# A change to a kernel

A Trainium2 kernel in raw Bass. Each change is traced through the code before it is run; then its result is given, and at the end why.

## The inputs

From the reference program:

~~~python
D_MODEL = 1024
BATCH = 1
SEQ = 512
DEPTH = 1
GRID_W = 64
CTX_LEN = 256
MIX_WIDTH = D_MODEL // 2
HEAD_DIM = 64
GQA_HEADS = MIX_WIDTH // HEAD_DIM
GQA_KV_HEADS = GQA_HEADS // 4
NA_HEADS = MIX_WIDTH // HEAD_DIM
NA_WIN_ROWS = 8
NA_WIN_COLS = 16
FOURIER_WIDTH = MIX_WIDTH
FOURIER_GROUPS = 4
FOURIER_GROUP_DIM = FOURIER_WIDTH // FOURIER_GROUPS
CONV_WIDTH = MIX_WIDTH
CONV_KERNEL = 31
N_BRANCHES = 4
N_EXPERTS = 16
N_EXPERT_GROUPS = 4
EXPERTS_PER_GROUP = N_EXPERTS // N_EXPERT_GROUPS
TOP_K = 2
EXPERT_FF = D_MODEL // 2
Q_BLOCK = 128
ROPE_THETA = 10000.0
EPS = 1e-6
ATTN_SCALE = HEAD_DIM ** -0.5
GQA_Q_WIDTH = GQA_HEADS * HEAD_DIM
GQA_KV_WIDTH = GQA_KV_HEADS * HEAD_DIM
NA_WIDTH = NA_HEADS * HEAD_DIM
PROJ_SIZES = (GQA_Q_WIDTH, GQA_KV_WIDTH, GQA_KV_WIDTH, NA_WIDTH, NA_WIDTH, NA_WIDTH,
              FOURIER_WIDTH, 2 * CONV_WIDTH, N_BRANCHES * D_MODEL)
PROJ_SPLITS = tuple(int(v) for v in np.cumsum(PROJ_SIZES)[:-1])
DEPTH_2 = 2
RET_HEADS = 4
def setup_inputs(seed=0):
    out = dict(first_inputs(seed))
    for name, value in second_inputs(seed + 1).items():
        if name != "x":
            out[name + "_2"] = value
    return out
def setup_inputs(seed=0):
    import zlib
    import numpy as np
    out = dict(_drawn_inputs(seed))
    spreads = {}
    factors = {'norm1_g': 3.274,
     'q_norm_g': 8.0,
     'k_norm_g': 8.0,
     'na_rpb': 8.0,
     'conv_b': 3.572,
     'conv_norm_g': 5.69,
     'attn_norm_w_2': 2.677,
     'ret_norm_w_2': 6.888,
     'dsa_kv_norm_w_2': 8.0,
     'final_norm_w_2': 2.669}
    for name, (base, spread) in spreads.items():
        noise = np.random.default_rng([zlib.crc32(name.encode()), seed]).standard_normal(out[name].shape)
        drawn = base * np.exp(spread * noise) if base else spread * noise
        out[name] = jnp.asarray(drawn.astype(out[name].dtype))
    for name, factor in factors.items():
        out[name] = (out[name] * factor).astype(out[name].dtype)
    return out
~~~

## The kernel

This version passes the check below. Parts that the changes do not touch are left out, as marked.

~~~python
from contextlib import ExitStack
import concourse.bass as bass
from concourse import mybir
import numpy as np
F32 = mybir.dt.float32
F32R = mybir.dt.float32r
I32 = mybir.dt.int32
ALU = mybir.AluOpType
ACT = mybir.ActivationFunctionType
AX = mybir.AxisListType
P = 128
D = 1024
S = 512
C = 256
HD = 64
NK = D // P
NT = S // P
NC = C // P
UN = 512
UK = UN // P
# ... lines 21 to 27 stand in the diff
FF = 4096
NHEADS = 16
KEYS = S + C
# ... lines 31 to 33 left out
WIN = 127
# ... lines 35 to 42 left out
V_BMOD, V_N1, V_N2, V_ATT, V_MLP, V_CB, V_CG, V_C, V_CC, V_ALL = 0, 48, 56, 64, 80, 96, 100, 104, 112, 120
# ... lines 44 to 47 left out
    def at(self, name, k=1):
# ... lines 49 to 53 left out
    def next(self, name, k=1):
        v = self.at(name, k)
        self.skip(name, k)
        return v
    def skip(self, name, k=1):
        self.n[name] = self.n.get(name, 0) + k
# ... lines 60 to 62 left out
        before = dict(self.n)
# ... lines 64 to 74 left out
        self.nc, self.ctx = nc, ctx
# ... lines 76 to 91 left out
def program(nc, t, out, turns, only_first=False):
    ctx = ExitStack()
    with ctx:
        def sb(name, shape, dt=F32):
            return ctx.enter_context(nc.sbuf_tensor(name, shape, dt))
        def flat(ap):
            return ap.rearrange("p a b -> p (a b)")
        sems = Sems(nc, ctx)
        X = sb("X", [P, NT, D])
        BIG = sb("BIG", [P, NT * D])
        hH, hL = sb("hH", [P, NK, S], F32R), sb("hL", [P, NK, S], F32R)
        aH, aL = sb("aH", [P, UK, S], F32R), sb("aL", [P, UK, S], F32R)
        W = [sb(f"W{i}", [P, UK, UN]) for i in range(2)]
        WH = [sb(f"WH{i}", [P, UK, UN], F32R) for i in range(2)]
        WL = [sb(f"WL{i}", [P, UK, UN], F32R) for i in range(2)]
        ST = [sb(f"ST{i}", [P, UK, S]) for i in range(2)]
        G = sb("G", [P, NK, S])
        Z = sb("Z", [P, 4, S + 2 * PADT])
        F = sb("F", [P, 2, 512])
        AT = sb("AT", [P, 3 * KEYS])
        QS = [sb(f"QS{i}", [P, S]) for i in range(2)]
        KS = [sb(f"KS{i}", [P, KEYS]) for i in range(2)]
        VS = [sb(f"VS{i}", [P, KEYS // P, HD]) for i in range(2)]
        ES = [sb(f"ES{i}", [P, 14, 64]) for i in range(2)]
        VT = sb("VT", [P, V_ALL])
        MODP = sb("MODP", [P, 52, 2])
        MOD = MODP[:, 4:52, :]
        CF = sb("CF", [P, 2, NK, 2])
# ... lines 120 to 122 left out
        IDN = sb("IDN", [P, P])
        MSK = sb("MSK", [P, 64])
        CM = sb("CM", [P, P])
        RNW = sb("RNW", [P, 256])
        RB = sb("RB", [P, NEXP])
        WR2 = sb("WR2", [P, NK, 2 * NEXP], F32R)
        WRH, WRL = WR2[:, :, 0:NEXP], WR2[:, :, NEXP:2 * NEXP]
        GATE = sb("GATE", [P, NT, NEXP])
        SM = sb("SM", [P, 4, 32])
        MXA, MXB, NM, DEN, RD = (sb(n, [P, 2]) for n in ("MXA", "MXB", "NM", "DEN", "RD"))
# ... lines 133 to 136 left out
        BKP = ctx.enter_context(nc.psum_tensor("BKP", [P, 2048], F32))
        BK = [BKP[:, i * 512:(i + 1) * 512] for i in range(4)]
        SC = ctx.enter_context(nc.psum_tensor("SCP", [P, 1024], F32))
        TP = ctx.enter_context(nc.psum_tensor("TPP", [P, 1024], F32))
        OB = [BK[0][:, 0:HD], BK[1][:, 0:HD]]
        OT = [BK[0][s * HD:(s + 1) * HD, :] for s in range(2)]
        SCS = [SC[:, :], BKP[:, 1024:2048]]
# ... lines 144 to 148 left out
        rpb_d = nc.dram_tensor("rpb_scratch", (8 * 15, 64, WIN), F32).ap()
        h2_d = nc.dram_tensor("h2_scratch", (S, D), F32).ap()
        yk_d = nc.dram_tensor("yk_scratch", (2 * S, D), F32).ap()
        XN = BIG[:].rearrange("p (t d) -> p t d", t=NT)
        BV = BIG[:].rearrange("p (k s) -> p k s", k=NK)
        cH = flat(aH[:]).rearrange("p (k s) -> p k s", k=NK)
        cL = flat(aL[:]).rearrange("p (k s) -> p k s", k=NK)
        CTX = [flat(ST[i][:])[:, 0:D] for i in range(2)]
        CTN = flat(G[:])[:, 0:2 * D].rearrange("p (t d) -> p t d", t=2)
# ... lines 158 to 164 left out
        SB = [AT[:, 2 * KEYS:3 * KEYS], flat(W[1][:, 2:4, :])[:, 0:KEYS]]
# ... lines 166 to 168 left out
        DENS, RDS = (F[:, 1, c * 8:c * 8 + 8].rearrange("p (s t) -> p s t", s=2) for c in range(2))
        TINY = F[:, 1, 16:17]
        RDW = [AT[:, c:c + 256].rearrange("p (t s c) -> p t s c", t=2, s=2) for c in (512, 1280)]
        WO2 = [BK[3], SC[:, 512:1024]]
        WOR = [ST[0][:], ST[1][:], G[:, 4:8, :], G[:, 0:4, :]]
        WOH = [[aH[:], aL[:], aH[:], WH[l][:]] for l in range(2)]
        WOL = [[WL[l][:], WL[1 - l][:], WL[l][:], aL[:]] for l in range(2)]
        TB = [TP[:, 0:512], TP[:, 512:1024], SC[:, 0:512], SC[:, 512:1024]]
        YF = F[:, 0, :]
# ... lines 178 to 184 stand in the diff
        CWR = F[0:NTAP, 1, :]
        WR = Z[:, 0, 0:NK * NEXP].rearrange("p (k e) -> p k e", k=NK)
        RPB = Z[0:120, 1, 0:WIN]
        RC = flat(ES[1][:])[:, 0:256].rearrange("p (t d) -> p t d", t=NT)
        RS = flat(ES[1][:])[:, 256:512].rearrange("p (t d) -> p t d", t=NT)
        GQ, GK = flat(ES[1][:])[:, 512:576], flat(ES[1][:])[:, 576:640]
        KNW = flat(ES[1][:])[:, 512:640]
        ONE = AT[:, 1024:1152]
        CVM, CVR, CVW = AT[:, 0:512], AT[:, 512:1024], AT[:, 1152:1664]
# ... lines 194 to 202 left out
        CU, CT = G[:, 0:4, :], G[:, 4:8, :]
# ... lines 204 to 211 left out
        IX = [SEL[:, tt, 0:(tt + 1) * P] for tt in range(NT)]
# ... lines 213 to 228 left out
        YT = [XN[:, 2 + b, :] for b in range(2)]
# ... lines 230 to 245 left out
        BANKS = [f"bank_free{j}" for j in range(4)]
        @block.sync
        def _(sp):
            T = Tally(sp, turns, "sp", {})
            slot = [0]
            def unit(src, n=UN, paused=False):
                s = slot[0]
                slot[0] ^= 1
                sp.wait_ge(sems["w_lo"], T.next("w_lo"))
                if paused:
                    sp.sem_inc(sems["paused"], 1)
                sp.dma_start(W[s][:, :, 0:n], src.rearrange("(k p) n -> p k n", p=P)).then_inc(sems[f"w_landed{s}"], 16)
            def blk(w, col, n=UN, paused=False):
                for r in range(2):
                    unit(w[r * UN:(r + 1) * UN, bass.ds(col, n)], n, paused)
            def load(dst, src, name):
                sp.dma_start(dst, src).then_inc(sems[name], 16)
            def row(ap, n):
                return ap.rearrange("(o n) -> o n", o=1).to_broadcast([P, n])
# ... lines 265 to 275 left out
            load(VR[V_CC:V_ALL, :], rows(t["c_ctx"]), "vec_landed")
# ... lines 277 to 329 stand in the diff
            def next_gates(u, col):
                sp.wait_ge(sems["side_lo"], T.next("side_lo", 4))
                sp.sem_inc(sems["paused"], 1)
                gate_unit(u, col)
# ... lines 334 to 408 left out
            def mixed_heads(wo):
# ... lines 410 to 447 left out
                sp.wait_ge(sems["head_o"], T.next("head_o", 2))
# ... lines 449 to 454 stand in the diff
            def na_bias(h, s):
                for rr in range(2):
                    src = bass.AP(rpb_d.tensor, h * (15 * 64 * WIN) + ((1 - rr) * 64 * WIN + 63),
# ... lines 458 to 557 left out
            pool.memset(RPB, 0.0).then_inc(sems["rpb_zero"], 1)
# ... lines 559 to 637 left out
        def _(pe):
# ... lines 639 to 662 left out
                    mm.then_inc(sems["gemm_done"], 4 // nj)
# ... lines 664 to 668 left out
            def blk(act, form, n=UN, nj=4, ready=None):
                unit(act, 0, form, n, True, False, nj, ready)
                unit(act, 4, form, n, False, True, nj, ready)
            def turn(name, src, nt, nk):
                for k in range(nk):
                    if k >= 2:
                        pe.wait_ge(sems[name + "_free"], T.next(name + "_free"))
                    for i in range(nt):
                        c0 = (k % 2) * 512 + i * P
                        mm = pe.transpose(TP[:, c0:c0 + P], src(i, k), IDN[:])
                    mm.then_inc(sems[name + "_tr"], 1)
                pe.wait_ge(sems[name + "_free"], T.next(name + "_free", min(2, nk)))
            def normed_blk():
# ... lines 682 to 684 left out
                    mm.then_inc(sems["norm_tr"], 1)
                def rest(j):
                    if j == 0:
                        for k in range(4, NK):
                            turned(k)
                pe.wait_ge(sems["norm_xn"], T.next("norm_xn", NT))
# ... lines 691 to 694 left out
            cols_of = lambda v: (lambda i, k: v[:, i, k * P:(k + 1) * P])
# ... lines 696 to 702 left out
            def mod_column(i):
                pe.wait_ge(sems["bank_free0"], T.next("bank_free0"))
                pe.wait_ge(sems["mod_out"], i)
                for j in range(4):
# ... lines 707 to 714 stand in the diff
                    pe.wait_ge(sems["bank_free0"], T.at("bank_free0"))
                for k in range(UK):
                    for wp in (WH, WL):
# ... lines 718 to 723 left out
            mod_column(NMOD - 1)
            T.skip("bank_free0", -1)
# ... lines 726 to 735 stand in the diff
            blk(h, "T", ready="norm_lo")
# ... lines 737 to 741 left out
            pe.wait_ge(sems["tm_ready"], T.next("tm_ready"))
# ... lines 743 to 748 stand in the diff
                for part in range(2):
                    for k in range(4):
                        mm = pe.matmul(SC[:, part * 512:(part + 1) * 512], TM[:, k, g * P:(g + 1) * P],
# ... lines 752 to 756 left out
                for part in range(2):
                    mm = pe.matmul(TP[:, 0:512], DG[:, part * P:(part + 1) * P], F[:, part, :],
                                   start=part == 0, stop=part == 1)
# ... lines 760 to 766 stand in the diff
                if n % 4 == 0:
# ... lines 768 to 776 left out
            def attend(count, loads, keys, PTB, read, beside=None):
                chunks = lambda n: range(0, keys(n % NT), 512)
                def scores(n):
# ... lines 780 to 783 left out
                    for c0 in range(0, nk, 512):
                        c1 = min(nk, c0 + 512)
                        dst = SCS[n % 2][:, c0:c1]
                        pe.matmul(dst, QX[s][:, tt * P:(tt + 1) * P], KX[s][:, c0:c1], start=True, stop=False,
                                  skip_group_check=True)
                        mm = pe.matmul(dst, QX[s][:, tt * P:(tt + 1) * P], KL[s][:, c0:c1], start=False, stop=True,
                                       skip_group_check=True)
# ... lines 791 to 877 left out
                    mm.then_inc(sems["norm_tr"], 1)
# ... lines 879 to 896 left out
                        pe.wait_ge(sems["norm_lo"], T.next("norm_lo", 2))
# ... lines 898 to 968 left out
            pe.wait_ge(sems["norm_xn"], T.next("norm_xn", NT))
            pe.wait_ge(sems["bc_gb"], T.next("bc_gb"))
            pe.wait_ge(sems["wr_lo"], T.next("wr_lo"))
            def routed(k):
                pe.wait_ge(sems["norm_lo"], T.next("norm_lo"))
# ... lines 974 to 980 left out
                    pe.wait_ge(sems["norm_free"], T.next("norm_free"))
# ... lines 982 to 984 left out
                mm.then_inc(sems["norm_tr"], 1)
                if k >= 2:
                    routed(k - 2)
            pe.wait_ge(sems["norm_free"], T.next("norm_free", 2))
# ... lines 989 to 1038 left out
                    mm.then_inc(sems["gemm_done"], 4)
# ... lines 1040 to 1074 left out
                    def go(j):
                        index()
                        if j == 3 and IXTURNS[u] == 5:
                            index()
# ... lines 1079 to 1156 left out
        def _(act):
# ... lines 1158 to 1160 left out
            def hi(raw=None):
                s = slot[0]
                slot[0] ^= 1
                act.wait_ge(sems[f"w_landed{s}"], T.next(f"w_landed{s}", 16))
                act.wait_ge(sems["gemm_done"], T.next("gemm_done:w", 4))
                act.activation(WH[s][:], W[s][:] if raw is None else raw, ACT.Copy).then_inc(sems["w_hi"], 1)
            def unit(evac=None, more=True):
                if more:
                    hi()
                T.skip("gemm_done:out", 4)
                if evac is not None:
                    T.skip("gemm_done:out", -4)
                    evac()
                    T.skip("gemm_done:out", 4)
            def blk(evac=None, more=True):
                unit()
                unit(evac, more)
                for b in BANKS:
                    T.skip(b)
            def out(j, nj=4):
                act.wait_ge(sems["gemm_done"], T.at("gemm_done:out", (j + 1) * (4 // nj)))
            def copies(dst, cols=UN, nj=4, ready=None, each=None):
                def go():
                    for j in range(nj):
                        out(j, nj)
                        if each:
                            each(j)
                        act.activation(dst(j), BK[j][:, 0:cols], ACT.Copy).then_inc(sems[BANKS[j]], 1)
                    for j in range(nj, 4):
                        act.sem_inc(sems[BANKS[j]], 1)
                    if ready:
                        act.wait_ge(sems[BANKS[nj - 1]], T.at(BANKS[nj - 1]))
                        act.sem_inc(sems[ready], 1)
                return go
# ... lines 1195 to 1201 left out
            def sink(name, nk, dst, w=S):
                for k in range(nk):
                    act.wait_ge(sems[name + "_tr"], T.next(name + "_tr"))
                    act.activation(dst(k), TP[:, (k % 2) * 512:(k % 2) * 512 + w], ACT.Copy).then_inc(
                        sems[name + "_free"], 1)
                act.wait_ge(sems[name + "_free"], T.next(name + "_free", nk))
            def split(name, nk, dst, w=S):
                T.skip(name + "_tr", nk)
# ... lines 1210 to 1215 stand in the diff
                    act.activation(dst[:, k, :], TB[k % 4], ACT.Copy, scale=scale(k)).then_inc(sems["norm_hi"], 1)
            def half_square(i, hf, ready):
                act.wait_ge(sems[ready], T.next(ready))
                cols = slice(hf * UN, (hf + 1) * UN)
                act.activation(XN[:, i, cols], X[:, i, cols], ACT.Square, scale=1.0 / 32,
                               accum_out=SM[:, hf, i:i + 1]).then_inc(sems["norm_ss"], 1)
            def tile_square(i, ready):
                act.wait_ge(sems[ready], T.next(ready))
                for hf in range(2):
                    cols = slice(hf * UN, (hf + 1) * UN)
                    act.activation(XN[:, i, cols], X[:, i, cols], ACT.Square, scale=1.0 / 32,
                                   accum_out=SM[:, hf, i:i + 1]).then_inc(sems["norm_ss"], 1)
            def squares(name, src, nt, ready=None):
                for i in range(nt):
                    if ready:
                        act.wait_ge(sems[ready], T.next(ready))
                    act.activation((CTN if nt == NC else XN)[:, i, :], src(i), ACT.Square, accum_out=SM[:, 0, i:i + 1]).then_inc(
                        sems[name + "_ss"], 1)
                    act.wait_ge(sems[name + "_ss"], T.next(name + "_ss"))
# ... lines 1235 to 1262 stand in the diff
                norms_in(i)
                for m in (2 * i + 2, 2 * i + 3):
                    if m < 2 * NMOD:
# ... lines 1266 to 1269 left out
                T.skip("bank_free0")
# ... lines 1271 to 1281 stand in the diff
                act.activation(vt[:, 0:nt, :], TM[:, 0:nt, P:256], ACT.Copy).then_inc(sems["act_self"], 1)
# ... lines 1283 to 1292 left out
            act.sem_inc(sems["st_filled1"], 1)
# ... lines 1294 to 1373 left out
            def mixed_attention(l):
# ... lines 1375 to 1387 left out
                        act.wait_ge(sems["norm_tr"], T.next("norm_tr"))
                        act.activation(hH[:, n - 2, :], WO2[n - 2], ACT.Copy).then_inc(sems["norm_hi"], 1)
# ... lines 1390 to 1395 left out
                        act.wait_ge(sems[["side_landed0", "side_landed1", "side_back0", "side_back1"][u]], T.next(["side_landed0", "side_landed1", "side_back0", "side_back1"][u], 16))
# ... lines 1397 to 1419 left out
                    body(i, i == 0, i == 5)
# ... lines 1421 to 1426 stand in the diff
            attend(8, lambda tt: KEYS, True, PTB_1, gates, True)
            hi(G[:, 4:8, :])
            def skip_banks():
                for b in BANKS:
                    T.skip(b)
# ... lines 1432 to 1464 left out
                act.activation(hH[:, k, :], BV[:, k, :], ACT.Copy).then_inc(sems["norm_hi"], 1)
# ... lines 1466 to 1492 left out
                        act.wait_ge(sems["gemm_done"], free + 4)
                    if m > 2:
                        act.wait_ge(sems["gemm_done"], done + 4 * (m - 2))
# ... lines 1496 to 1502 left out
                    act.wait_ge(sems["gemm_done"], done + 4 * (UNIT_AT[n + 1, 5] + 1))
# ... lines 1504 to 1523 left out
                        act.wait_ge(sems["gemm_done"], done + 4 * (UNIT_AT[n, 3] + 1))
# ... lines 1525 to 1537 left out
                    sems["norm_ss"], 1)
                if i + 2 < NT:
                    weighted(i + 2)
                act.wait_ge(sems["norm_ss"], T.next("norm_ss"))
                act.wait_ge(sems["x4"], T.next("x4"))
                act.activation(Y2[:, i, :], XN[:, i, :], ACT.Square, scale=1.0 / 32, accum_out=SM[:, 1, i:i + 1]).then_inc(
                    sems["norm_ss"], 1)
                T.skip("norm_ss")
            act.wait_ge(sems["norm_rd"], T.next("norm_rd"))
# ... lines 1547 to 1560 left out
                    def go(j):
                        relu()
                        if j == 3 and IXTURNS[u] == 5:
                            relu()
# ... lines 1565 to 1581 left out
                    act.sem_inc(sems["st_filled1"], 1)
# ... lines 1583 to 1590 left out
                    def go():
                        for j in range(4):
                            indexed(u)(j)
# ... lines 1594 to 1673 left out
        def _(v):
# ... lines 1675 to 1679 left out
            def link(ins):
                ins.then_inc(sems[link_sem], 1)
                v.wait_ge(sems[link_sem], T.next(link_sem))
            def lo(raw=None):
                s = slot[0]
                slot[0] ^= 1
                v.wait_ge(sems["w_hi"], T.next("w_hi"))
                v.tensor_tensor(WL[s][:], W[s][:] if raw is None else raw, WH[s][:].bitcast(F32), ALU.subtract).then_inc(
                    sems["w_lo"], 1)
                T.skip("w_lo")
            def unit(evac=None, more=True):
                if more:
                    lo()
                if evac is not None:
                    evac()
                T.skip("gemm_done:out", 4)
            def blk(evac=None, more=True):
                unit()
                unit(evac, more)
                skip_banks()
            def skip_banks():
                for b in BANKS:
                    T.skip(b)
            def out(j):
                v.wait_ge(sems["gemm_done"], T.at("gemm_done:out", j + 1))
# ... lines 1705 to 1715 left out
            def normed(name, src, dst, nt):
                stats(src, name, nt, D)
# ... lines 1718 to 1729 stand in the diff
                    src = TP[:, (k % 2) * 512:(k % 2) * 512 + w]
                    if scale is None:
                        ins = v.tensor_copy(F[:, k % 2, 0:w], src)
                    elif bias is None:
                        ins = v.tensor_scalar(F[:, k % 2, 0:w], src, scale(k), None, ALU.mult)
                    else:
                        ins = v.tensor_scalar(F[:, k % 2, 0:w], src, scale(k), bias(k), ALU.mult, ALU.add)
# ... lines 1737 to 1744 stand in the diff
                link(v.tensor_scalar(m, SM[:, 0, i:i + 1], SM[:, 1, i:i + 1], EPS, ALU.add, ALU.add))
                v.tensor_scalar(half, m, -0.5, None, ALU.mult)
# ... lines 1747 to 1751 left out
            def tile_norm(i, count):
                y = root(i, "norm", count)
                v.tensor_scalar(XN[:, i, :], X[:, i, :], y, None, ALU.mult).then_inc(sems["norm_xn"], 1)
                T.skip("norm_xn")
            def split_direct(nk, H, L, scale):
                for k in range(nk):
                    v.wait_ge(sems["norm_hi"], T.next("norm_hi"))
                    v.scalar_tensor_tensor(L[:, k, :], TB[k % 4], scale(k), H[:, k, :].bitcast(F32), ALU.mult,
                                           ALU.subtract).then_inc(sems["norm_lo"], 1)
                T.skip("norm_tr", nk)
                v.wait_ge(sems["norm_lo"], T.next("norm_lo", nk))
# ... lines 1763 to 1782 left out
            v.sem_inc(sems["gemm_done"], 8)
# ... lines 1784 to 1788 left out
            for m in range(2):
                ins = v.tensor_copy(CF[:, 1, :, m], TP[:, V_C + 8 * m:V_C + 8 * m + 8])
# ... lines 1791 to 1793 left out
            link(v.tensor_tensor(CF[:, 0, :, :], CF[:, 0, :, :], CF[:, 1, :, :], ALU.mult))
            v.sem_inc(sems["cs_val"], 1)
# ... lines 1796 to 1820 stand in the diff
                norms_in(i)
                for m in (2 * i + 2, 2 * i + 3):
                    if m < 2 * NMOD:
                        mod_lo(m)
                v.wait_ge(sems["mod_col"], T.next("mod_col"))
# ... lines 1826 to 1846 stand in the diff
            unit()
            skip_banks()
# ... lines 1849 to 1851 left out
            v.wait_ge(sems["tm_in"], T.next("tm_in"))
# ... lines 1853 to 1860 stand in the diff
                    v.tensor_tensor(Z[:, j, PADT:PADT + S], BK[j], CT[:, j, :], ALU.mult).then_inc(sems[BANKS[j]], 1)
                v.wait_ge(sems[BANKS[3]], T.at(BANKS[3]))
            v.wait_ge(sems["rpb_stored"], T.at("rpb_stored", 16 * 8))
            link(v.memset(Z[:], 0.0))
            blk(conv_in, False)
            def attend(count, keys, bias, put_out, load_incs, other=None, beside=None):
                def remainders(s):
# ... lines 1868 to 1871 left out
                    v.tensor_tensor(KL[s][:, 0:nk], KS[s][:, 0:nk], KX[s][:, 0:nk].bitcast(F32),
                                    ALU.subtract).then_inc(sems["head_lo"], 1)
                def top(n, bias):
# ... lines 1875 to 1879 left out
                    if bias is None:
                        ins = v.tensor_reduce(NM[:, c:c + 1], SCS[c][:, 0:nk], AX.X, ALU.max, negate=True)
                    else:
                        v.sem_inc(sems["paused"], 1)
                        ins = bias(n // NT, n % NT, SCS[c], SB[c], NM[:, c:c + 1])
# ... lines 1885 to 1929 left out
                def go(i, s):
                    v.tensor_copy(ST[b][s * HD:(s + 1) * HD, bass.ds(i, 1), :].rearrange("p a q -> p (a q)"),
                                  OT[s]).then_inc(sems["head_oe"], 1)
# ... lines 1933 to 1940 left out
                def go(i, n):
                    if n < 4 or j0 == 0 or not (isinstance(i, int) and i == 3):
                        gate_lo(1 - n // 4, n % 4)
                    if isinstance(i, int) and i * 2 * NT + n == NTAP:
                        return
                    at = n if isinstance(i, int) and i == 0 else i * (2 * NT) + n
                    for j in (j0, j0 + 1):
                        x, w = Z[:, j, bass.ds(at, S)], CW[:, j, bass.ds(at, 1)]
                        if isinstance(i, int) and i == 0 and n == 0:
                            ins = v.tensor_scalar(CU[:, j, :], x, w, None, ALU.mult)
                        else:
                            ins = v.scalar_tensor_tensor(CU[:, j, :], x, w, CU[:, j, :], ALU.mult, ALU.add)
                    link(ins)
# ... lines 1954 to 1997 left out
                        v.wait_ge(sems["norm_hi"], T.next("norm_hi"))
                        v.tensor_tensor(hL[:, n - 2, :], WO2[n - 2], hH[:, n - 2, :].bitcast(F32), ALU.subtract).then_inc(
                            sems["norm_lo"], 1)
# ... lines 2001 to 2094 left out
                def go():
                    v.wait_ge(sems["act_ready"], 2 * i + hb + 1)
                    for j in range(4):
                        dst = BV[:, hb * 4 + j, :] if i == 0 else F[:, j % 2, :]
                        out(j)
                        v.tensor_tensor(dst, BK[j], GTS[hb][:, j, :], ALU.mult).then_inc(sems[BANKS[j]], 1)
                        if i:
                            v.wait_ge(sems[BANKS[j]], T.at(BANKS[j]))
                            link(v.tensor_tensor(BV[:, hb * 4 + j, :], BV[:, hb * 4 + j, :], F[:, j % 2, :], ALU.add))
                    v.wait_ge(sems[BANKS[3]], T.at(BANKS[3]))
                    v.sem_inc(sems["side_used"], 1)
# ... lines 2106 to 2130 left out
                v.wait_ge(sems["norm_hi"], T.next("norm_hi"))
                v.tensor_tensor(hL[:, k, :], BV[:, k, :], hH[:, k, :].bitcast(F32), ALU.subtract).then_inc(sems["norm_lo"], 1)
# ... lines 2133 to 2138 left out
            v.wait_ge(sems["x_landed"], 16 * 2 * NT)
# ... lines 2140 to 2159 left out
                def go():
                    for j in range(4):
                        xs = X[:, j, hb * UN:(hb + 1) * UN]
                        out(j)
                        v.tensor_tensor(F[:, j % 2, :], BK[j], GB[:, hb * UN:(hb + 1) * UN], ALU.mult).then_inc(
                            sems[BANKS[j]], 1)
                        v.wait_ge(sems[BANKS[j]], T.at(BANKS[j]))
                        link(v.tensor_tensor(xs, xs, F[:, j % 2, :], ALU.add))
                        v.sem_inc(sems["x2"], 1)
                        if hb and j:
                            tile_norm(j - 1, 5 if j == 1 else 1)
                    if hb:
                        tile_norm(3, 1)
# ... lines 2173 to 2176 left out
            v.wait_ge(sems["norm_lo"], T.next("norm_lo", NK))
            v.wait_ge(sems["norm_xn"], T.at("norm_xn", 0))
# ... lines 2179 to 2286 left out
                def rest(j):
                    v.wait_ge(sems["hid_hi"], T.next("hid_hi"))
                    v.tensor_tensor(aL[:, j, :], F[:, j % 2, :], aH[:, j, :].bitcast(F32), ALU.subtract).then_inc(
                        sems["hid_lo"], 1)
                def go():
                    for j in range(4):
                        out(j)
                        if j >= 2:
                            v.wait_ge(sems["hid_lo"], T.next("hid_lo"))
                        make(F[:, j % 2, :], j).then_inc(sems[BANKS[j]], 1)
                        if j:
                            rest(j - 1)
                    rest(3)
                    v.wait_ge(sems["hid_lo"], T.next("hid_lo", 2))
# ... lines 2301 to 2355 left out
            v.wait_ge(sems["norm_ss"], T.next("norm_ss", 2 * NT))
# ... lines 2357 to 2359 left out
            v.sem_inc(sems["norm_rd"], 1)
# ... lines 2361 to 2370 left out
                v.tensor_scalar(XN[:, i, :], XN[:, i, :], SM[:, 2, 4 + i:5 + i], None, ALU.mult).then_inc(sems["norm_xn"], 1)
            v.wait_ge(sems["norm_xn"], T.next("norm_xn", NT))
# ... lines 2373 to 2538 left out
    col = np.arange(64)
# ... lines 2540 to 2560 left out
        "k_ropec": tiles(np.repeat(np.cos(ang), 2, -1)),
        "k_ropes": tiles(np.repeat(np.sin(ang), 2, -1) * sign),
# ... lines 2563 to 2585 left out
    for _ in range(2):
# ... lines 2587 to 2593 left out
~~~

## The check

Each version is built for the chip and then run in the instruction-level simulator with its race detector on. The run must end, and the outputs must be finite and agree with the reference within bounds. A version can fail by a data race, a semaphore race, a deadlock, NaN or inf, wrong values, a read of memory that it has not written, or a refusal by the build. The simulator fills memory that was never written with NaN and refuses most reads of bytes that still belong to an earlier tile.

## Change 1, to the kernel above

~~~diff
--- before.py
+++ after.py
@@ -21,7 +21,8 @@
 SCALE = HD ** -0.5
 EPS = 1e-6
 NEG = -1.0e30
-NMOD = 12
+NMOD = 4
+NLATE = 8
 NTAP = 31
 PADT = NTAP // 2
 NEXP = 16
@@ -178,7 +179,13 @@
         QX = [flat(WH[s][:])[:, 0:S] for s in range(2)]
         KX = [flat(WH[s][:])[:, S:S + KEYS] for s in range(2)]
         KL = [flat(WH[s][:])[:, S + KEYS:S + 2 * KEYS] for s in range(2)]
-        MW = [W[0][:], W[1][:], G[:, 4:8, :], AT[:, 0:UK * UN].rearrange("p (k n) -> p k n", k=UK)]
+        MW = [W[0][:], W[1][:], G[:, 4:8, :], AT[:, 0:UK * UN].rearrange("p (k n) -> p k n", k=UK),
+              BV[:, 0:4, :], BV[:, 4:8, :]]
+        MW_AT = [0, 1, 2, 3, 4, 5, 2, 3]
+        MW_SEM = ["w_landed0", "w_landed1", "w_landed2", "w_landed3", "side_landed0", "side_landed1"]
+        LATE = [X[:, 2 * u:2 * u + 2, :].rearrange("p t (h c) -> p (t h) c", h=2) for u in range(2)]
+        LSUM = [QS[0][:], QS[1][:], KS[0][:, 0:512], KS[1][:, 0:512]] + [G[:, i, :] for i in range(4)]
+        ONES = MODP[:, 0:2, :].rearrange("p a b -> p (a b)")
         GB, GF = AT[:, 0:D], AT[:, D:2 * D]
         DG = AT[:, 2048:2304]
         VR = F[0:V_ALL, 0, 0:P]
@@ -277,53 +284,76 @@
             load(CWR, t["conv_w"][0], "vec_landed")
             load(IDN[:], t["k_ident"], "vec_landed")
             def mod_unit(m):
-                load(MW[m % 4], t["w_mod"][0][m % 2 * UN:(m % 2 + 1) * UN, m // 2 * UN:(m // 2 + 1) * UN]
-                     .rearrange("(k p) n -> p k n", p=P), f"w_landed{m % 4}")
-            for m in range(4):
+                load(MW[MW_AT[m]], t["w_mod"][0][m % 2 * UN:(m % 2 + 1) * UN, m // 2 * UN:(m // 2 + 1) * UN]
+                     .rearrange("(k p) n -> p k n", p=P), MW_SEM[MW_AT[m]])
+            def late_unit(u):
+                if u < 2:
+                    sp.wait_ge(sems["norm_xn"], NC + NT)
+                else:
+                    sp.wait_ge(sems["mod_lo"], 2 * NMOD + u - 1)
+                load(LATE[u % 2], t["w_mod"][0][u % 2 * UN:(u % 2 + 1) * UN, (NMOD + u // 2) * UN:(NMOD + u // 2 + 1) * UN]
+                     .rearrange("(k p) n -> p k n", p=P), f"side_landed{u % 2}")
+            def rpb_row(h):
+                load(rpb_d[h * 15:(h + 1) * 15], RPB[h * 15:(h + 1) * 15, :].unsqueeze(1).to_broadcast([15, 64, WIN]),
+                     "rpb_stored")
+            for m in range(2):
                 mod_unit(m)
-            def small(m):
-                if m < 6:
-                    load(CTX[m - 4], t["ctx"][0, (m - 4) * P:(m - 3) * P, :], "ctx_landed")
-                elif m < 10:
-                    load(X[:, m - 6, :], t["x"][0, (m - 6) * P:(m - 5) * P, :], "x_landed")
-                elif m == 10:
-                    load(WR, t["w_router"].rearrange("(k p) e -> p k e", p=P), "wr_landed")
-                elif m == 11:
-                    sp.wait_ge(sems["rpb_zero"], T.next("rpb_zero"))
-                    load(RPB[:, 48:79], t["na_rpb"][0].rearrange("h m c -> (h m) c"), "rpb_landed")
-                elif m == 12:
-                    load(RC, t["k_ropec"], "tab_landed")
-                elif m == 13:
-                    load(RS, t["k_ropes"], "tab_landed")
-                elif m == 14:
-                    load(GQ, row(t["q_norm_g"][0], HD), "tab_landed")
-                elif m == 15:
-                    load(GK, row(t["k_norm_g"][0], HD), "tab_landed")
-                elif m == 16:
-                    load(MSK[:], t["k_colmask"], "tab_landed")
-                elif m == 17:
-                    load(CM[:], t["k_causal"], "tab_landed")
-                elif m == 18:
-                    load(RB[:], row(t["router_bias"], NEXP), "tab_landed")
-            for m in range(4, 2 * NMOD):
+            for i in range(NC):
+                load(CTX[i], t["ctx"][0, i * P:(i + 1) * P, :], "ctx_landed")
+            for m in range(2, 4):
+                mod_unit(m)
+            for i in range(NT):
+                load(X[:, i, :], t["x"][0, i * P:(i + 1) * P, :], "x_landed")
+            for m in range(4, 6):
+                mod_unit(m)
+            w = t["w_in"][0]
+            for m in range(6, 8):
                 sp.wait_ge(sems["mod_lo"], m - 3)
                 mod_unit(m)
-                small(m)
-            sp.wait_ge(sems["mod_lo"], 2 * NMOD)
-            w = t["w_in"][0]
+            blk(w, 512, 256)
+            load(WR, t["w_router"].rearrange("(k p) e -> p k e", p=P), "wr_landed")
+            load(RC, t["k_ropec"], "tab_landed")
+            load(RS, t["k_ropes"], "tab_landed")
+            load(GQ, row(t["q_norm_g"][0], HD), "tab_landed")
+            load(GK, row(t["k_norm_g"][0], HD), "tab_landed")
+            load(MSK[:], t["k_colmask"], "tab_landed")
+            load(CM[:], t["k_causal"], "tab_landed")
+            load(RB[:], row(t["router_bias"], NEXP), "tab_landed")
+            sp.wait_ge(sems["rpb_zero"], T.next("rpb_zero"))
+            load(RPB[:, 48:79], t["na_rpb"][0].rearrange("h m c -> (h m) c"), "rpb_landed")
+            blk(w, 1280)
+            blk(w, 1792)
+            blk(w, 0)
             sp.wait_ge(sems["rpb_landed"], T.next("rpb_landed", 16))
-            for h, (col, n) in enumerate(((512, 256), (1280, UN), (1792, UN), (0, UN), (1280, UN), (512, 256), (768, UN),
-                                          (1792, UN))):
-                blk(w, col, n)
-                load(rpb_d[h * 15:(h + 1) * 15], RPB[h * 15:(h + 1) * 15, :].unsqueeze(1).to_broadcast([15, 64, WIN]),
-                     "rpb_stored")
+            late_unit(0)
+            late_unit(1)
+            blk(w, 1280)
+            rpb_row(0)
+            rpb_row(1)
+            blk(w, 512, 256)
+            blk(w, 768)
+            late_unit(2)
+            late_unit(3)
+            rpb_row(2)
+            rpb_row(3)
+            blk(w, 1792)
+            late_unit(4)
+            late_unit(5)
+            rpb_row(4)
+            rpb_row(5)
             blk(w, 2304)
-            sp.wait_ge(sems["norm_tr"], T.next("norm_tr", NK))
+            late_unit(6)
+            late_unit(7)
+            sp.wait_ge(sems["norm_tr"], T.next("norm_tr", 2 * NK))
             load(BV[:, 0:4, :], t["k_dftc"].rearrange("(k p) s -> p k s", p=P), "fou_landed")
             load(BV[:, 4:8, :], t["k_dfts"].rearrange("(k p) s -> p k s", p=P), "fou_landed")
             sp.wait_ge(sems["st_filled1"], 4)
             load(DG, t["k_dftg"], "fou_landed")
+            rpb_row(6)
+            rpb_row(7)
             blk(w, 3328)
+            for u in range(8, 2 * NLATE):
+                late_unit(u)
             blk(w, 2816)
             def gate_unit(u, col):
                 load(gblk(GWS[u]), t["w_in"][0][:, bass.ds(col, 256)].rearrange("(k p) c -> p k c", p=P), f"side_landed{u}")
@@ -449,6 +479,7 @@
                 sp.sem_inc(sems["paused"], 1)
             for s in range(2):
                 sp.wait_ge(sems[f"st_written{s}"], T.at(f"st_written{s}", stored(STORES_1, s, "nv" if s else "kv")))
+            sp.wait_ge(sems["mod_lo"], 2 * NMOD + 2 * NLATE)
             for u in range(2):
                 gate_unit(u, 3840 + 256 * u)
             sp.wait_ge(sems["rpb_stored"], T.at("rpb_stored", 16 * 8))
@@ -707,8 +738,6 @@
                     mm = pe.transpose(TP[:, j * 4:j * 4 + 4], F[0:4, 0, j * P:(j + 1) * P], IDN[0:4, 0:4])
                 mm.then_inc(sems["mod_col"], 1)
             pe.wait_ge(sems["bank_free0"], T.next("bank_free0"))
-            for b in range(4):
-                T.skip(f"w_landed{b}", 16 * 2 * NMOD // 4)
             for m in range(2 * NMOD):
                 pe.wait_ge(sems["mod_lo"], m + 1)
                 if m % 2 == 0 and m > 0:
@@ -726,10 +755,21 @@
             pe.wait_ge(sems["mod_out"], NMOD)
             pe.wait_ge(sems["norm_xn"], T.next("norm_xn", NC))
             turn("norm", cols_of(CTN), NC, NK)
+            blk(cx, "T", 256, 2, "norm_lo")
             pe.wait_ge(sems["norm_xn"], T.next("norm_xn", NT))
-            turn("norm", cols_of(XN), NT, NK)
-            blk(cx, "T", 256, 2, "norm_lo")
-            blk(cx, "F")
+            def x_turned(k0):
+                def go(j):
+                    k = k0 + j
+                    if k >= 2:
+                        pe.wait_ge(sems["norm_free"], T.next("norm_free"))
+                    for i in range(NT):
+                        c0 = (k % 2) * 512 + i * P
+                        mm = pe.transpose(TP[:, c0:c0 + P], XN[:, i, k * P:(k + 1) * P], IDN[:])
+                    mm.then_inc(sems["norm_tr"], 1)
+                return go
+            unit(cx, 0, "F", UN, True, False, each=x_turned(0))
+            unit(cx, 4, "F", UN, False, True, each=x_turned(4))
+            pe.wait_ge(sems["norm_free"], T.next("norm_free", 2))
             pe.wait_ge(sems["tm_ready"], T.next("tm_ready"))
             turn("sink", cols_of(TM), NC, 1)
             blk(cx, "T", UN, 2)
@@ -743,6 +783,15 @@
             turn("sink", cols_of(TM), NT, 1)
             blk(h, "T")
             blk(h, "T")
+            def late_sums(first):
+                for i in range(first, first + 4):
+                    pe.wait_ge(sems["mod_lo"], 2 * NMOD + 2 * (i + 1))
+                    for j in range(4):
+                        c = 512 + (i * 4 + j) * 4
+                        mm = pe.matmul(TP[:, c:c + 4], LSUM[i][:, j * P:(j + 1) * P], ONES, start=True, stop=True,
+                                       skip_group_check=True)
+                mm.then_inc(sems["mod_col"], 1)
+            late_sums(0)
             pe.wait_ge(sems["fou_landed"], T.next("fou_landed", 48))
             pe.wait_ge(sems["fou_in"], T.next("fou_in"))
             for g in range(4):
@@ -760,7 +809,9 @@
                 mm.then_inc(sems["fo_b"], 1)
             pe.wait_ge(sems["fo_o"], T.next("fo_o"))
             blk(h, "F")
+            late_sums(4)
             blk(h, "F")
+            pe.wait_ge(sems["mod_out"], NMOD + 2)
             def gates(n):
                 u, j, half = n // 4, n % 4 // 2, n % 2
                 wh, wl = gblk(GWH[u]), gblk(GWL[u])
@@ -1210,6 +1261,10 @@
                 for k in range(nk):
                     act.wait_ge(sems[name + "_free"], T.next(name + "_free"))
                     act.activation(dst[:, k, :], F[:, k % 2, 0:w], ACT.Copy).then_inc(sems[name + "_hi"], 1)
+            def x_split(ks):
+                for k in ks:
+                    act.wait_ge(sems["norm_free"], T.next("norm_free"))
+                    act.activation(hH[:, k, :], F[:, k % 2, :], ACT.Copy).then_inc(sems["norm_hi"], 1)
             def split_direct(nk, dst, scale):
                 for k in range(nk):
                     act.wait_ge(sems["norm_tr"], T.next("norm_tr"))
@@ -1235,28 +1290,26 @@
             act.wait_ge(sems["vec_cp"], T.next("vec_cp"))
             act.activation(CF[:, 0, :, :], CF[:, 1, :, :], ACT.Sigmoid).then_inc(sems["cs_sig"], 1)
             def norms_in(i):
-                if i in (3, 4):
-                    act.wait_ge(sems["ctx_landed"], T.next("ctx_landed", 16))
-                    act.activation(CTN[:, i - 3, :], CTX[i - 3], ACT.Square, accum_out=SM[:, 0, i - 3:i - 2]).then_inc(
-                        sems["norm_ss"], 1)
-                if i == 5:
+                if i == 0:
+                    for j in range(NC):
+                        act.wait_ge(sems["ctx_landed"], T.next("ctx_landed", 16))
+                        act.activation(CTN[:, j, :], CTX[j], ACT.Square, accum_out=SM[:, 0, j:j + 1]).then_inc(
+                            sems["norm_ss"], 1)
+                if i == 2:
                     act.wait_ge(sems["norm_rd"], T.next("norm_rd"))
-                if 5 <= i < 9:
-                    act.wait_ge(sems["x_landed"], T.next("x_landed", 16))
-                    act.activation(XN[:, i - 5, :], X[:, i - 5, :], ACT.Square, accum_out=SM[:, 0, i - 5:i - 4]).then_inc(
-                        sems["norm_ss"], 1)
-                if i == 9:
-                    act.wait_ge(sems["norm_rd"], T.next("norm_rd"))
-                    act.wait_ge(sems["wr_landed"], T.next("wr_landed", 16))
-                    act.activation(WRH, WR, ACT.Copy).then_inc(sems["wr_hi"], 1)
+                    for j in range(NT):
+                        act.wait_ge(sems["x_landed"], T.next("x_landed", 16))
+                        act.activation(flat(ST[j % 2][:])[:, D:2 * D], X[:, j, :], ACT.Square,
+                                       accum_out=SM[:, 0, j:j + 1]).then_inc(sems["norm_ss"], 1)
                     T.skip("norm_ss", NC + NT)
             act.wait_ge(sems["cs_val"], 1)
             act.activation(CR[:, :, 0:2], CF[:, 0, :, :], ACT.Copy).then_inc(sems["mod_hi"], 1)
             def mod_hi(m):
-                act.wait_ge(sems[f"w_landed{m % 4}"], T.next(f"w_landed{m % 4}", 16))
+                landed = MW_SEM[MW_AT[m]]
+                act.wait_ge(sems[landed], T.next(landed, 16))
                 if m >= 2:
                     act.wait_ge(sems["mod_used"], m - 1)
-                act.activation(WH[m % 2][:], MW[m % 4], ACT.Copy).then_inc(sems["mod_hi"], 1)
+                act.activation(WH[m % 2][:], MW[MW_AT[m]], ACT.Copy).then_inc(sems["mod_hi"], 1)
             mod_hi(0)
             mod_hi(1)
             for i in range(NMOD):
@@ -1271,11 +1324,19 @@
             hi()
             act.wait_ge(sems["mod_out"], NMOD)
             split("norm", NK, cH, C)
-            split("norm", NK, hH[:])
             s = begin(STORES_1, "ctx_kv")
             blk(copies(lambda j: TM[:, j, 0:256], 256, 2, "tm_in"))
             s1 = begin(STORES_1, "ctx_nk")
-            blk(copies(lambda j: ST[s1][:, j, 0:C], C, 4, "st_filled1"))
+            unit()
+            T.skip("norm_tr", NK)
+            x_split(range(0, 4))
+            hi()
+            x_split(range(4, NK))
+            act.wait_ge(sems["wr_landed"], T.next("wr_landed", 16))
+            act.activation(WRH, WR, ACT.Copy).then_inc(sems["wr_hi"], 1)
+            unit(copies(lambda j: ST[s1][:, j, 0:C], C, 4, "st_filled1"), False)
+            for b in BANKS:
+                T.skip(b)
             def kv_sink(nt, ready):
                 vt = flat(ST[0][:, 2:4, :]).rearrange("p (t c) -> p t c", t=8)
                 sink("sink", 1, lambda k: ST[0][:, 0, 0:nt * P], nt * P)
@@ -1421,6 +1482,8 @@
                 output(5)
                 T.skip("head_o:free", 2)
             act.sem_inc(sems["gt_ev"], 1)
+            for u in range(2):
+                T.skip(f"side_landed{u}", 16 * NLATE)
             for q in range(4):
                 gate_hi(0, q)
             attend(8, lambda tt: KEYS, False, PTB_1, gates)
@@ -1718,12 +1781,12 @@
                 for i in range(nt):
                     v.tensor_scalar(dst[:, i, :], src(i), SM[:, 2, i:i + 1], None, ALU.mult).then_inc(sems[name + "_xn"], 1)
                 v.wait_ge(sems[name + "_xn"], T.next(name + "_xn", nt))
-            def split(name, nk, H, L, scale, bias=None, w=S):
+            def split(name, nk, H, L, scale, bias=None, w=S, ks=None):
                 def rest(k):
                     v.wait_ge(sems[name + "_hi"], T.next(name + "_hi"))
                     v.tensor_tensor(L[:, k, :], F[:, k % 2, 0:w], H[:, k, :].bitcast(F32), ALU.subtract).then_inc(
                         sems[name + "_lo"], 1)
-                for k in range(nk):
+                for k in ks or range(nk):
                     v.wait_ge(sems[name + "_tr"], T.next(name + "_tr"))
                     if k >= 2:
                         v.wait_ge(sems[name + "_lo"], T.next(name + "_lo"))
@@ -1737,8 +1800,9 @@
                     ins.then_inc(sems[name + "_free"], 1)
                     if k:
                         rest(k - 1)
-                rest(nk - 1)
-                v.wait_ge(sems[name + "_lo"], T.next(name + "_lo", 2))
+                if k == nk - 1:
+                    rest(nk - 1)
+                    v.wait_ge(sems[name + "_lo"], T.next(name + "_lo", 2))
             def root(i, name, count):
                 v.wait_ge(sems[name + "_ss"], T.next(name + "_ss", count))
                 m, half, y, work = SM[:, 3, i:i + 1], SM[:, 3, 8 + i:9 + i], SM[:, 2, i:i + 1], SM[:, 3, 16 + i:17 + i]
@@ -1796,25 +1860,18 @@
             v.wait_ge(sems["mod_hi"], 1)
             link(v.tensor_tensor(CR[:, :, 2:4], CF[:, 0, :, :], CR[:, :, 0:2].bitcast(F32), ALU.subtract))
             T.skip("bank_free0", NMOD)
+            v.memset(ONES, 1.0)
             def norms_in(i):
-                if i == 5:
+                if i == 1:
                     stats(None, "norm", NC, D)
                     for j in range(NC):
                         v.tensor_scalar(CTN[:, j, :], CTX[j], SM[:, 2, j:j + 1], None, ALU.mult).then_inc(sems["norm_xn"], 1)
                     v.wait_ge(sems["norm_xn"], T.next("norm_xn", NC))
-                if i == 9:
+                if i == 3:
                     stats(None, "norm", NT, D)
-                if 9 <= i < 11:
-                    for j in (2 * i - 18, 2 * i - 17):
-                        v.tensor_scalar(XN[:, j, :], X[:, j, :], SM[:, 2, j:j + 1], None, ALU.mult).then_inc(
-                            sems["norm_xn"], 1)
-                if i == 11:
-                    v.wait_ge(sems["norm_xn"], T.next("norm_xn", NT))
-                    v.wait_ge(sems["wr_hi"], T.next("wr_hi"))
-                    v.tensor_tensor(WRL, WR, WRH.bitcast(F32), ALU.subtract).then_inc(sems["wr_lo"], 1)
             def mod_lo(m):
                 v.wait_ge(sems["mod_hi"], m + 2)
-                v.tensor_tensor(WL[m % 2][:], MW[m % 4], WH[m % 2][:].bitcast(F32), ALU.subtract).then_inc(sems["mod_lo"], 1)
+                v.tensor_tensor(WL[m % 2][:], MW[MW_AT[m]], WH[m % 2][:].bitcast(F32), ALU.subtract).then_inc(sems["mod_lo"], 1)
             mod_lo(0)
             mod_lo(1)
             for i in range(NMOD):
@@ -1826,21 +1883,56 @@
                 v.tensor_reduce(MOD[:, i * 4:i * 4 + 4, :], TP[:, 0:16].rearrange("p (j h m) -> p j m h", h=2, m=2), AX.X,
                                 ALU.add).then_inc(sems["mod_out"], 1)
             v.wait_ge(sems["mod_out"], NMOD)
+            link(v.tensor_tensor(MOD[:, 0:16, :], MOD[:, 0:16, :], VT[:, V_BMOD:V_BMOD + 16].unsqueeze(2).to_broadcast([P, 16, 2]),
+                                 ALU.add))
+            for r, m in ((0, 0), (1, 1)):
+                ins = v.scalar_tensor_tensor(AF[:, r, :], MOD[:, 8:16, m], 1.0, VT[:, V_N1:V_N2], ALU.add, ALU.mult)
+            link(ins)
             lo()
-            link(v.tensor_tensor(MOD, MOD, VT[:, V_BMOD:V_N1].unsqueeze(2).to_broadcast([P, 48, 2]), ALU.add))
-            for r, c0, m, g in ((0, 8, 0, V_N1), (1, 8, 1, V_N1), (2, 32, 0, V_N2)):
-                ins = v.scalar_tensor_tensor(AF[:, r, :], MOD[:, c0:c0 + 8, m], 1.0, VT[:, g:g + 8], ALU.add, ALU.mult)
-            link(ins)
             split("norm", NK, cH, cL, lambda k: AF[:, 1, k:k + 1], lambda k: MOD[:, k, 1:2], C)
-            split("norm", NK, hH[:], hL[:], lambda k: AF[:, 0, k:k + 1], lambda k: MOD[:, k, 0:1])
+            for j in range(NT):
+                v.tensor_scalar(XN[:, j, :], X[:, j, :], SM[:, 2, j:j + 1], None, ALU.mult).then_inc(sems["norm_xn"], 1)
+            v.wait_ge(sems["norm_xn"], T.next("norm_xn", NT))
+            unit()
+            lo()
+            skip_banks()
+            T.skip("gemm_done:out", 4)
+            lo()
+            x_split = lambda ks: split("norm", NK, hH[:], hL[:], lambda k: AF[:, 0, k:k + 1], lambda k: MOD[:, k, 0:1], ks=ks)
+            x_split(range(0, 4))
             v.wait_ge(sems["tab_landed"], T.next("tab_landed", 16 * 7))
-            blk()
             v.wait_ge(sems["tm_in"], T.next("tm_in"))
             rms(heads4(TM[:, 0:NC, 0:P]), NC, 2, GK)
             v.sem_inc(sems["tm_ready"], 1)
+            lo()
+            x_split(range(4, NK))
+            v.wait_ge(sems["wr_hi"], T.next("wr_hi"))
+            v.tensor_tensor(WRL, WR, WRH.bitcast(F32), ALU.subtract).then_inc(sems["wr_lo"], 1)
+            T.skip("gemm_done:out", 8)
+            skip_banks()
             blk()
-            blk()
-            blk()
+            def late(u):
+                v.wait_ge(sems[f"side_landed{u % 2}"], 16 * (u // 2 + 2))
+                acc = LSUM[u // 2]
+                for k in range(UK):
+                    c = CF[:, 0, u % 2 * UK + k, 0:1]
+                    if u % 2 == 0 and k == 0:
+                        link(v.tensor_scalar(acc, LATE[0][:, 0, :], c, None, ALU.mult))
+                    else:
+                        link(v.scalar_tensor_tensor(acc, LATE[u % 2][:, k, :], c, acc, ALU.mult, ALU.add))
+                v.sem_inc(sems["mod_lo"], 1)
+            def late_columns(first):
+                v.wait_ge(sems["mod_col"], T.next("mod_col"))
+                c = 16 + 4 * first
+                at = 512 + 16 * first
+                link(v.tensor_tensor(MOD[:, c:c + 16, 0], TP[:, at:at + 64].rearrange("p (c n) -> p c n", n=4)[:, :, 0],
+                                     VT[:, V_BMOD + c:V_BMOD + c + 16], ALU.add))
+                v.sem_inc(sems["mod_out"], 1)
+            unit()
+            unit()
+            skip_banks()
+            late(0)
+            late(1)
             v.wait_ge(sems["tm_in"], T.next("tm_in"))
             unit()
             rms(heads4(TM), NT, 8, GQ)
@@ -1853,8 +1945,18 @@
             rms(heads4(TM[:, :, 0:P]), NT, 2, GK)
             rope(heads4(TM[:, :, 0:P]), NT, 2)
             v.sem_inc(sems["tm_ready"], 1)
-            for _ in range(4):
-                blk()
+            for u in (2, 4, 6):
+                unit()
+                late(u)
+                unit()
+                skip_banks()
+                late(u + 1)
+            late_columns(0)
+            for u in range(8, 2 * NLATE):
+                late(u)
+            blk()
+            late_columns(4)
+            link(v.scalar_tensor_tensor(AF[:, 2, :], MOD[:, 32:40, 0], 1.0, VT[:, V_N2:V_N2 + 8], ALU.add, ALU.mult))
             def conv_in():
                 for j in range(4):
                     out(j)
~~~

### Trace

**Step 1. The diff, hunk by hunk.**
- Constants: `NMOD` 12 to 4, new `NLATE = 8`.
- Views: `MW` gains the two halves of `BV`. `MW_AT` and `MW_SEM` choose slots and semaphores. `LATE` is two halves of `X`, `LSUM` is QS, KS and G rows 0-3, and `ONES` is `MODP[:, 0:2, :]`.
- sp: new load order, late units into `X` on `side_landed0/1`, rpb rows spread out, `norm_tr` wait 8 to 16, and a wait on `mod_lo` before the gate loads.
- pe: `w_landed` skip removed, x transposes placed inside the `cx` "F" units, `late_sums` into TP columns 512-639, and a wait on `mod_out`.
- act: `x_split`, x squares into ST, one `norm_rd` wait removed, `side_landed` skip added.
- v: `split` takes `ks`; `late`, `late_columns`; MOD and AF built in parts.

**Step 2. Early mod slots.** Units 0-7 use slots 0,1,2,3,4,5,2,3. Unit 6 reuses slot 2 after `mod_lo` 3 and unit 7 reuses slot 3 after `mod_lo` 4, so units 2 and 3 are consumed. The first `blk(w, 512, 256)` overwrites W[0] and W[1]. Is that guarded now that the `2 * NMOD` wait is gone? sp has already passed `mod_lo` 4 at m = 7, which covers units 0 and 1. Slots 4 and 5 are `BV`, alias of XN. The first XN write follows `v.wait_ge(sems["mod_out"], NMOD)` on v, after all eight mod reads. The squares that once wrote XN now go to ST columns D:2D, beside CTX in 0:D. G rows 4-7 do not meet CTN in rows 0-3.

**Step 3. ST scratch.** For j = 0..3 the targets are ST0, ST1, ST0, ST1. Tiles 0 and 2 write the same bytes from the same engine, with ST1 between. Nobody reads them before ST is rewritten by act. ScalarE is strict FIFO in the Trainium skill (PSUM page), which speaks of queue order; no semaphore separates the two writes. The contents are discarded, so only a detector that counts same-engine write-after-write could object. This remains a small risk.

**Step 4. Split in two calls.** With `ks = range(0, 4)`, v fills F slots 0,1,0,1 and runs `rest(0..2)`; `rest(3)` is held back. The second call starts at k = 4. It waits for `norm_lo` 3, which is k = 2, writes F[:, 0], then `rest(3)` reads F[:, 1]. At k = 7 the tail runs and takes two waits, so 6 + 2 = 8. Between the calls stands `rms(...)`. Does it scratch in F[:, 1]? Its body is left out, so this is open.

**Step 5. Transposes inside the units.** `x_turned(0)` runs k = 0..3; k = 2 waits for the first x `norm_free`, k = 4 for the third, k = 7 for the sixth, and the final wait takes two: eight. v reaches `x_split` after its fourth `lo`, which needs act's fourth `hi` and gemm unit 2, already issued by pe. The fifth `hi` needs unit 3, which needs x turns 0-2 and so one free from v; v gives four before the fifth `lo`. Act's `x_split` does not need the fifth weight. No cycle. TP banks are disjoint from BK. The `each` keyword is used without being added; the signature is left out.

**Step 6. Late loads.** `late_unit(0)` overwrites X after `norm_xn` 6, so all XN products are done reading X. Unit u >= 2 waits `mod_lo` 8 + u - 1, meaning late(u-2) is done: u = 2 waits 9, u = 15 waits 22. `late(u)` waits 16*(u//2+2): 32 for u = 0, since slots 4/5 used 16; u = 15 gives 144 = 16 + 8*16. Act's count is 16 + 128 = 144. X is reloaded, as `x_landed` 16 * 2 * NT requires. The sp wait for `mod_lo` 24 stands ahead of the gate loads; the reload line is left out.

**Step 7. Deadlock between late units and weights.** After late(1), v has taken nine `lo`. Weight units 9-14 need no further late unit; `late_unit(2)` needs `mod_lo` 9, ready. The (2, 4, 6) loop interleaves: late(4) needs load 4, which waits late(2); late(6) needs late(4). Then `unit()` for the 3328 block needs its load, after `st_filled1` 4 and the fou loads. pe at `late_sums(0)` waits `mod_lo` 16, that is late(7), which follows that `lo`. That `lo` needs only gemm units pe issued earlier. late(8) to late(15) need no pe work beyond `late_sums(0)`, whose `mod_col` `late_columns(0)` awaits ahead of them. Closed.

**Step 8. The late arithmetic.** `LATE[u % 2][:, k, :]` holds rows (u%2)*512 + k*128 + p, and the scalar is `CF[:, 0, u % 2 * UK + k, 0:1]`, the matching silu value. The matmul with ones sums the partitions. Both operands are plain F32 SBUF tensors with a four-column output, which is legal. For i = 7, j = 3, c = 636, ending at 640. `late_columns(0)` reads 512-575 and `late_columns(4)` reads 576-639, writing MOD 16-31 and 32-47, each plus V_BMOD. Only index 0 is written; index 1 of columns 16-47 stays unwritten. The printed reader `AF[:, 2, :]` takes index 0.

**Step 9. PSUM and buffers.** `late_sums` uses TP's second bank; the preceding sink and the fourier matmuls use the first. `late_sums(4)` waits for `mod_lo` 18 and up, incremented after v read the first columns. Each matmul is a complete group, and clearing bits leaves data, as the Trainium skill's PSUM page states. pe waits `mod_out` 6 before later TP use. `ONES` is written on v well before late(1) increments `mod_lo`. G rows 0-3 become CU only after `late_columns(4)`. Scratch of rms and rope against QS, KS and X is left out.

**Step 10. The dropped `norm_rd` wait.** Formerly act consumed two; now only one at i = 2, while v still calls `stats` twice. If `stats` increments it, the later `act.wait_ge(sems["norm_rd"], T.next("norm_rd"))` asks one too few and passes early. Does harm follow? `stats` and act's next lines are left out. The skipped count is a real discrepancy; whether an unordered access follows it cannot be read here.

**Step 11. Counts on other semaphores.** The removed pe `w_landed` skip has no printed pe wait that uses it. sp's `norm_tr` 16 equals the 8 ctx plus 8 x turns. `rpb_row` runs eight times, matching `16 * 8`. RPB and WR are inside Z, whose memset follows `rpb_stored` 128 and v's own `wr_lo`.

**Step 12. Weighing.** No printed line gives a certain fault. The doubts are the `norm_rd` count, then rms scratch against the pending F[:, 1], each of which would be a data race. The riskiest new access is the late weights overwriting X; it is closed by `sp.wait_ge(sems["norm_xn"], NC + NT)` and the `mod_lo` pacing. The forecast is that it passes, with a data race as the main alternative.

Verdict before the run: it passes the check (chance of passing: 64 in 100).

### Result

The version failed with a semaphore race.

~~~text
SemaphoreRace: Activation (I-12284) waits for semaphore $103 ctx_landed >= 16, which can be met by SP (I-65) (incremented it to 16) and also by SP (I-66) (incremented it to 32): on hardware the wait may pass after either.
~~~

## Why change 1 failed

Another version passed the same check. Against the failing version:

~~~diff
--- before.py
+++ after.py
@@ -181,6 +181,7 @@
         KL = [flat(WH[s][:])[:, S + KEYS:S + 2 * KEYS] for s in range(2)]
         MW = [W[0][:], W[1][:], G[:, 4:8, :], AT[:, 0:UK * UN].rearrange("p (k n) -> p k n", k=UK),
               BV[:, 0:4, :], BV[:, 4:8, :]]
+        SQUARED = [flat(ST[0][:])[:, D:2 * D], flat(ST[1][:])[:, D:2 * D], SC[:, :], BKP[:, D:2 * D]]
         MW_AT = [0, 1, 2, 3, 4, 5, 2, 3]
         MW_SEM = ["w_landed0", "w_landed1", "w_landed2", "w_landed3", "side_landed0", "side_landed1"]
         LATE = [X[:, 2 * u:2 * u + 2, :].rearrange("p t (h c) -> p (t h) c", h=2) for u in range(2)]
@@ -1291,17 +1292,18 @@
             act.activation(CF[:, 0, :, :], CF[:, 1, :, :], ACT.Sigmoid).then_inc(sems["cs_sig"], 1)
             def norms_in(i):
                 if i == 0:
+                    act.wait_ge(sems["ctx_landed"], T.next("ctx_landed", 16 * NC))
                     for j in range(NC):
-                        act.wait_ge(sems["ctx_landed"], T.next("ctx_landed", 16))
                         act.activation(CTN[:, j, :], CTX[j], ACT.Square, accum_out=SM[:, 0, j:j + 1]).then_inc(
                             sems["norm_ss"], 1)
                 if i == 2:
                     act.wait_ge(sems["norm_rd"], T.next("norm_rd"))
+                    act.wait_ge(sems["x_landed"], T.next("x_landed", 16 * NT))
                     for j in range(NT):
-                        act.wait_ge(sems["x_landed"], T.next("x_landed", 16))
-                        act.activation(flat(ST[j % 2][:])[:, D:2 * D], X[:, j, :], ACT.Square,
+                        act.activation(SQUARED[j], X[:, j, :], ACT.Square,
                                        accum_out=SM[:, 0, j:j + 1]).then_inc(sems["norm_ss"], 1)
                     T.skip("norm_ss", NC + NT)
+                    T.skip("norm_rd")
             act.wait_ge(sems["cs_val"], 1)
             act.activation(CR[:, :, 0:2], CF[:, 0, :, :], ACT.Copy).then_inc(sems["mod_hi"], 1)
             def mod_hi(m):
~~~

The change issues both context loads back to back: `for i in range(NC): load(CTX[i], ..., "ctx_landed")`. Act, at `norms_in(0)`, asks `T.next("ctx_landed", 16)`, first 16, then 32. The only weight loads it has waited for by then, those of `mod_hi(0)` and `mod_hi(1)`, precede both. Nothing keeps load I-66 back until the wait for 16 has passed or until load I-65 has landed, so the message finds that wait met by either increment.

The original kernel has the same wait for 16, but at `i == 3`, after `mod_hi` of units 6 and 7, whose loads stand behind both context loads on the queue. No run shows what order the checker found there.

The repair's `T.next("ctx_landed", 16 * NC)` asks once for 32, which only both complete loads reach. That is a cure. `16 * NT` does likewise for x.

A chip could go wrong here: the Trainium skill's DMA page says two DMAs in flight sharing a semaphore can fill a count with each other's engine completions, leaving stale partitions. `ACT.Square` could then read part of `CTX[0]` before it lands. That page also denies completion order per issuing engine.

The trace in hindsight. No step visited `ctx_landed`. Step 1 noted the "new load order", step 2 followed only the mod slots, and step 11's "Counts on other semaphores" skipped it, as if per-tile waits stayed sound when loads move together. The printed sp loop, with no wait between its two loads, beside a wait for 16 then 32, showed it; the warning on shared semaphores is on the DMA page. Step 12's "No printed line gives a certain fault" was therefore false, and its main alternative, a data race, was not the failure that came.

Step 10 had a real second discrepancy: one `norm_rd` wait was dropped and its count not skipped. Step 12 kept it as a doubt only; the passing version adds `T.skip("norm_rd")`. What it would have done alone is not run.

Step 3 left the two writes to each ST half as a small risk; the passing version gives all four tiles their own target in `SQUARED`. Whether the checker would object is not run. Step 6 called x reloading right but never examined the four early x loads with waits of 16 each on one semaphore; act reaches those waits only after `mod_hi` of units 4 and 5, whose loads stand behind all four, and the message does not name them. The slot and count arithmetic in steps 4 and 6 to 8 recounts correctly.

To carry over. When a change moves several DMA loads that share one semaphore next to each other, check each partial wait: unless something holds the later load until that wait has passed or until the earlier load has landed, or the waiting engine has already waited for the full count of a load that stands behind them all on the same queue, with every one of these loads using all 16 DMA engines, wait for the full total instead.
